# A change to a kernel

A Trainium2 kernel in raw Bass. Each change is traced through the code before it is run; then its result is given, and at the end why.

## The inputs

From the reference program:

~~~python
D_MODEL = 2048
BATCH = 1
SEQ = 256
DEPTH = 1
MLA_HEADS = 16
MLA_QK_DIM = 128
MLA_V_DIM = 128
MLA_Q_RANK = 512
MLA_KV_RANK = 256
IDX_HEADS = 16
IDX_DIM = 64
IDX_TOPK_MAX = 256
Q_BLOCK = 128
GLA_HEADS = 4
GLA_KEY_DIM = D_MODEL // 2
GLA_VAL_DIM = D_MODEL
GLA_GATE_RANK = 16
GLA_GATE_TAU = 16.0
GLA_CHUNK = 64
FFN_HIDDEN = -(-8 * D_MODEL // (3 * 256)) * 256
N_MIXERS = 2
DEEPNORM_ALPHA = (2 * DEPTH) ** 0.25
DEEPNORM_BETA = (8 * DEPTH) ** -0.25
NORM_EPS = 1e-5
kernel_name = "hybrid_dsa_gla_deepnorm"
_drawn_inputs = setup_inputs
def setup_inputs(seed: int = 0) -> dict:
    key = jax.random.key(seed)
    ks = iter(jax.random.split(key, 64))
    def nrm(shape, scale):
        return jax.random.normal(next(ks), shape, jnp.float32) * scale
    def gain(n):
        return 1.0 + nrm((n,), 0.02)
    D, F = D_MODEL, FFN_HIDDEN
    beta = DEEPNORM_BETA
    inp = {"x": nrm((BATCH, SEQ, D), 1.0)}
    inp["l0_w_in"] = nrm((D, MLA_Q_RANK + MLA_KV_RANK + IDX_DIM + IDX_HEADS), D ** -0.5)
    inp["l0_q_norm"] = gain(MLA_Q_RANK)
    inp["l0_kv_norm"] = gain(MLA_KV_RANK)
    inp["l0_w_uq"] = nrm((MLA_Q_RANK, MLA_HEADS * MLA_QK_DIM), MLA_Q_RANK ** -0.5)
    inp["l0_w_qidx"] = nrm((MLA_Q_RANK, IDX_HEADS * IDX_DIM), MLA_Q_RANK ** -0.5)
    inp["l0_w_uk"] = nrm((MLA_HEADS, MLA_QK_DIM, MLA_KV_RANK), MLA_KV_RANK ** -0.5)
    inp["l0_w_uv"] = nrm((MLA_HEADS, MLA_KV_RANK, MLA_V_DIM), MLA_KV_RANK ** -0.5)
    inp["l0_w_out"] = nrm((MLA_HEADS * MLA_V_DIM, D), beta * (MLA_HEADS * MLA_V_DIM) ** -0.5)
    inp["l0_ln1_g"] = gain(D)
    inp["l0_ln1_b"] = nrm((D,), 0.02)
    inp["l0_ffn_gate"] = nrm((D, F), D ** -0.5)
    inp["l0_ffn_up"] = nrm((D, F), D ** -0.5)
    inp["l0_ffn_down"] = nrm((F, D), beta * F ** -0.5)
    inp["l0_ln2_g"] = gain(D)
    inp["l0_ln2_b"] = nrm((D,), 0.02)
    inp["l1_w_in"] = nrm((D, 2 * GLA_KEY_DIM + 2 * GLA_VAL_DIM + GLA_GATE_RANK), D ** -0.5)
    inp["l1_w_gk_up"] = nrm((GLA_GATE_RANK, GLA_KEY_DIM), GLA_GATE_RANK ** -0.5)
    inp["l1_b_gk"] = nrm((GLA_KEY_DIM,), 0.1)
    inp["l1_head_norm"] = gain(GLA_VAL_DIM // GLA_HEADS)
    inp["l1_w_out"] = nrm((GLA_VAL_DIM, D), beta * GLA_VAL_DIM ** -0.5)
    inp["l1_ln1_g"] = gain(D)
    inp["l1_ln1_b"] = nrm((D,), 0.02)
    inp["l1_ffn_gate"] = nrm((D, F), D ** -0.5)
    inp["l1_ffn_up"] = nrm((D, F), D ** -0.5)
    inp["l1_ffn_down"] = nrm((F, D), beta * F ** -0.5)
    inp["l1_ln2_g"] = gain(D)
    inp["l1_ln2_b"] = nrm((D,), 0.02)
    return inp
def setup_inputs(seed=0):
    import zlib
    import numpy as np
    out = dict(_drawn_inputs(seed))
    spreads = {}
    factors = {'l0_q_norm': 5.219,
     'l0_kv_norm': 8.0,
     'l0_ln1_g': 2.674,
     'l0_ln1_b': 2.734,
     'l0_ln2_g': 2.791,
     'l0_ln2_b': 2.75}
    for name, (base, spread) in spreads.items():
        noise = np.random.default_rng([zlib.crc32(name.encode()), seed]).standard_normal(out[name].shape)
        drawn = base * np.exp(spread * noise) if base else spread * noise
        out[name] = __import__('jax').numpy.asarray(drawn.astype(out[name].dtype))
    for name, factor in factors.items():
        out[name] = (out[name] * factor).astype(out[name].dtype)
    return out
~~~

## The kernel

This version passes the check below. Parts that the changes do not touch are left out, as marked.

~~~python
from contextlib import ExitStack
import numpy as np
import concourse.bass as bass
from concourse import mybir
F32 = mybir.dt.float32
F32R = mybir.dt.float32r
ACT = mybir.ActivationFunctionType
ALU = mybir.AluOpType
AX = mybir.AxisListType
P = 128
D = 2048
S = 256
TOK = S // P
KD = D // P
# ... lines 15 to 21 left out
FFN = 5632
KF = FFN // P
# ... lines 24 to 29 left out
KV = KV_RANK // P
# ... lines 31 to 37 left out
RAW_ELEMS = 2048
HALF = RAW_ELEMS // 2
RING = 4
# ... lines 41 to 66 left out
GC = 512
# ... lines 68 to 78 left out
FC = 2 * P
TILES = FFN // FC
TILE_HALVES = KD // 2
GU_EARLY = 5
T1_CHUNKS = (2, 0, 1, 3)
T1_HALVES = (4, 5, 0, 1, 2, 3, 6, 7)
# ... lines 85 to 108 stand in the diff
V_PAIRS = V_FFN + TILE_HALVES + HALVES_1
V_DOWN = V_PAIRS + len(FFN_STEPS)
V_OF = {step: V_PAIRS + n for n, step in enumerate(FFN_STEPS)}
FFN_ENDS = tuple(sorted([V_OF[p, "second", PLAIN - 1] for p in range(PAIRS)]
# ... lines 113 to 115 left out
DOWN_QUADS = (0, 2, 4, 6, 8, 10, 12)
DOWN_PAIRS = 2
B11, B21, B12, B22 = range(4)
S3, S2, S4 = range(3)
T1, T3, T2, T4 = range(4)
Q_BLOCK = (B11, B21, B11, B22, B12, B11, B21)
Q_SUM = {2: T1, 4: T3, 5: T2, 6: T4}
PRODUCTS = 7
FOLDS = 8
REST = ((18, 19), (20, 21)), ((14, 15), (16, 17), (18, 19), (20, 21))
def down_plan():
# ... lines 127 to 130 left out
    for pair in range(DOWN_PAIRS):
        between = [1, 3, 5, 7, 9, 11, 13]
        if pair == 0:
            first = [(tile, slot(pair, "both", (tile,))) for tile in between[:4]]
# ... lines 135 to 138 left out
        steps = []
        for q, (tile, other) in enumerate(zip(DOWN_QUADS, between)):
            b, c = slot(pair, "both", (tile,)), slot(pair, "both", (other,))
            product = [(pair, b, Q_BLOCK[n], 1, ("product", q, n)) for n in range(PRODUCTS)]
# ... lines 143 to 151 left out
DOWN_SLOTS, DOWN_UNITS = down_plan()
RING_BLOCKS = 2 * RING
LAST_LATE = RING
# ... lines 155 to 164 stand in the diff
        places[v], before[v] = at, max(held[x] for x in range(at, at + width))
        held.update((x, v) for x in range(at, at + width))
        at = (at + width) % RING_BLOCKS
    return places, before
PLACES, BEFORE = ring_places()
FREED = {v: min(w for w in BEFORE if BEFORE[w] >= v) for v in range(V_PAIRS, V_DOWN)}
# ... lines 171 to 174 left out
FIRST_REST = tuple(min(u for u, unit in enumerate(DOWN_UNITS) if unit[0] == pair
# ... lines 176 to 188 left out
def layer_kernel(nc, a):
    ctx = ExitStack()
    with ctx:
        def sb(name, shape, dt=F32):
            return ctx.enter_context(nc.sbuf_tensor(name, shape, dt))
        def sem(name):
            return ctx.enter_context(nc.semaphore(name))
        raw = sb("raw", [P, RING, RAW_ELEMS])
# ... lines 197 to 199 left out
        act_t = sb("act_t", [P, KD, 2, S], F32R)
        base_r = nc.sbuf_base
        hid_t = sb("hid_t", [P, KF, 2, S], F32R)
# ... lines 203 to 209 stand in the diff
        diag = sb("diag", [P, P])
        hid = sb("hid", [P, 2, TOK, FC])
        base_t = nc.sbuf_base
# ... lines 213 to 215 left out
        def at(base):
            offset = [base]
            def place(name, shape, dt=F32):
                t = nc.alloc_sbuf_tensor_at(name, shape, dt, offset=offset[0])
                offset[0] += int(np.prod(shape[1:])) * 4
                return t
            return place
        place = at(base_a)
# ... lines 224 to 230 left out
        place = at(base_a)
        in_hi = place("in_hi", [P, IN_RING, IN_COLS], F32R)
        in_lo = place("in_lo", [P, IN_RING, IN_COLS], F32R)
        place = at(base_r)
        held_hi = place("held_hi", [P, IN_HELD, IN_COLS], F32R)
        held_lo = place("held_lo", [P, IN_HELD, IN_COLS], F32R)
        place = at(base_a)
        out_hi = place("out_hi", [P, RING, HALF], F32R)
        out_lo = place("out_lo", [P, RING, HALF], F32R)
        place = at(base_r + HEADS * 2 * S * 4)
        gu_hi = place("gu_hi", [P, GU_EARLY, HALF], F32R)
        gu_lo = place("gu_lo", [P, GU_EARLY, HALF], F32R)
        place = at(base_r)
        down_hi = place("down_hi", [P, RING, HALF], F32R)
        down_lo = place("down_lo", [P, RING, HALF], F32R)
        place = at(base_r)
# ... lines 247 to 252 left out
        place = at(base_r)
        more_hi = place("more_hi", [P, 4, HALF], F32R)
        more_lo = place("more_lo", [P, 4, HALF], F32R)
        place = at(base_r + 2 * IN_HELD * IN_COLS * 4)
# ... lines 257 to 261 left out
        qidx_t = place("qidx_t", [P, IDX_HEADS * IDX_DIM // P, S])
        sq = place("sq", [P, Q_RANK])
        not_causal = place("not_causal", [P, KEYS])
# ... lines 265 to 278 stand in the diff
        ssq = small[:, 0:4]
        rms_v = small[:, 4:8]
        rstd4 = small[:, 8:12]
# ... lines 282 to 290 left out
        acc = ctx.enter_context(nc.psum_tensor("acc", [P, 4, 512], F32))
        tp = ctx.enter_context(nc.psum_tensor("tp", [P, 4, 512], F32))
# ... lines 293 to 303 left out
        hi_done = sem("hi_done")
        lo_done = sem("lo_done")
# ... lines 306 to 361 left out
        blocks_out = nc.dram_tensor("hid_blocks", (P, 4, 8 * 32), F32, kind="Internal").ap()
        ffn_turned = sem("ffn_turned")
# ... lines 364 to 375 stand in the diff
        seeded = sem("seeded")
        y_taken = sem("y_taken")
# ... lines 378 to 391 left out
        block = ctx.enter_context(nc.Block())
# ... lines 393 to 398 left out
        w_gu, w_pairs = a["w_gu"], a["w_pairs"]
        ring_hi, ring_lo = (w[:].rearrange("p r e -> p (r e)") for w in (w_hi, w_lo))
# ... lines 401 to 403 left out
        def used_ffn(i, h):
            n = TILE_HALVES - 1
            return (pe_used, USED_FFN + 3 + n * (i - 1) + h + 1) if h < n else (ffn_full, i + 1)
# ... lines 407 to 412 left out
        def used_step(v):
            if v < V_PAIRS:
                return used_ffn(1, v - V_FFN - TILE_HALVES)
            if v in FFN_ENDS:
                return ffn_full, 2 + FFN_ENDS.index(v)
            return pe_used, USED_PAIRS + v - V_PAIRS + 1 - sum(end < v for end in FFN_ENDS)
        def ring(v, width):
            return slice(PLACES[v] * GC, (PLACES[v] + width) * GC)
        def plain_index(p, tile, n):
            return 2 * PLAIN * (p - 1) + (n if tile == "first" else PLAIN + n)
# ... lines 423 to 434 stand in the diff
            if i == 0:
                return acc[:, 0:2, :]
# ... lines 437 to 454 left out
        def block_of(b, block, width=1):
# ... lines 456 to 470 left out
        def _(sp):
# ... lines 472 to 481 left out
            def rows(dst, first, full):
                for n in range(2):
                    row = a["ln_rows"][first + n:first + n + 1, :].broadcast_to([P, D])
                    sp.dma_start(dst[:, n, :], row).then_inc(full, 16)
            for n in range(2):
                load(R_QIDX + n, (R_QIDX + n) % RING, RAW_ELEMS, a["w_qidx"][n])
            for g in range(GROUPS):
# ... lines 489 to 491 left out
                if g == 0:
                    sp.dma_start(xn[:], a["x"].rearrange("(t p) d -> p t d", p=P)).then_inc(xn_full, 16)
            with sp.Fori(0, COL_GROUPS) as g:
                for j in range(RING):
                    load(R_OUT + RING * g + j, j, RAW_ELEMS,
                         w_out_rows[bass.ds(g * P, P), j * RAW_ELEMS:(j + 1) * RAW_ELEMS])
            sp.wait_ge(pv_full, HEADS)
            rows(ln1_rows, 0, ln1_rows_full)
            def load_tile(i):
# ... lines 501 to 520 stand in the diff
                    sp.wait_ge(lo_done, V_FFN + TILE_HALVES + m + 1)
                else:
                    before = divmod(m - PLAIN_SLOTS, 2 * PLAIN)
                    tile, h = divmod(before[1], PLAIN)
                    sp.wait_ge(lo_done, V_OF[before[0] + 1, ("first", "second")[tile], h] + 1)
                e0 = BLOCKS * RAW_ELEMS + n * HALF
# ... lines 527 to 533 stand in the diff
                    sp.wait_ge(down_lo_done, SLOT_LAST[b - RING] + 1)
                sp.dma_start(raw[:, down_slot(b), :], a["w_down"][b]).then_inc(raw_full[down_slot(b)], 16)
            def blocks_store(p):
                sp.wait_ge(local_done, p + 1)
                if p > 0:
                    sp.wait_ge(ffn_turned, BLOCK_MOVES * p)
                sp.dma_start(blocks_out, local[:].rearrange("p b c i t s -> p b (c i t s)")).then_inc(blocks_stored, 16)
            def blocks_load(p):
                sp.wait_ge(blocks_stored, 16 * (p + 1))
                if p > 0:
                    sp.wait_ge(ffn_lo, p)
                    sp.wait_ge(s_step, 4 * min(p, len(DOWN_QUADS)))
                src = blocks_out.rearrange("(n p) b e -> b p n e", n=4)
                for b in range(4):
                    dst = turned[32 * b:32 * b + 32, :, :, :, :, :].rearrange("p n c i t s -> p n (c i t s)")
                    sp.dma_start(dst, src[b]).then_inc(ffn_turned, 16)
# ... lines 550 to 580 stand in the diff
            for b in range(2, RING):
                load_down(b)
            sp.wait_ge(ffn_full, TILES)
            sp.wait_ge(x1_stored, 16)
            sp.dma_start(x1[:], x1_rows).then_inc(x1_back, 16)
# ... lines 586 to 605 left out
        def _(act):
# ... lines 607 to 632 left out
            def take(m, dst):
                act.wait_ge(acc_full, m + 1)
                src = acc[:, m % 4, :]
                if len(dst.shape) == 3:
                    src = src.rearrange("p (n s) -> p n s", s=S)
# ... lines 638 to 741 left out
            def hi_loop(used, raw_count, half, slot, n=HALF, first=None):
                first = half * n if first is None else first
# ... lines 744 to 772 left out
            def turned_hi(t, n):
                c = T1_CHUNKS[n] if t == 1 else n
                act.wait_ge(xt_full, CHUNKS * t + n + 1)
                src = tp[:, c, :].rearrange("p (k s) -> p k s", s=P)
                act.activation(act_t[:, 4 * c:4 * c + 4, 0, t * P:(t + 1) * P], src, ACT.Copy).then_inc(xt_hi, 1)
# ... lines 778 to 789 left out
            sqrt_step(1, 2)
            for n in range(CHUNKS):
# ... lines 792 to 799 stand in the diff
            def hid_hi(p):
# ... lines 801 to 806 stand in the diff
                hi_loop(used, fills(R_FFN + h // 2) + 1, h % 2, h // 2)
# ... lines 808 to 822 stand in the diff
                    act.wait_ge(t3_done, q + 1)
                elif n == P2:
                    act.wait_ge(part_full(kind)[B21], 16 * p)
                elif n == P3:
                    act.wait_ge(part_full(kind)[B22], 16 * p)
                elif n == P4:
# ... lines 829 to 842 stand in the diff
                        act.wait_ge(raw_full[h // 2], 16 * (fills(R_FFN + h // 2) + 1))
                    act.wait_ge(*used_step(BEFORE[v]))
                    act.activation(ring_hi[:, ring(v, 2)], raw[:, h // 2, h % 2 * HALF:(h % 2 + 1) * HALF],
                                   ACT.Copy).then_inc(hi_done, 1)
                else:
                    m = plain_index(p, kind, n)
                    act.wait_ge(plain_full[m % PLAIN_SLOTS], 16 * (m // PLAIN_SLOTS + 1))
                    act.wait_ge(*used_step(BEFORE[v]))
                    act.activation(ring_hi[:, ring(v, 2)], plain_raw(m), ACT.Copy).then_inc(hi_done, 1)
            def before_hi(v):
                for p in range(1, PAIRS):
# ... lines 854 to 866 stand in the diff
                for i, end in enumerate(FFN_ENDS):
                    if v == FREED[end]:
                        silu_step(1 + i)
            for h in range(HALVES_1):
                hi_1(h)
                if h == 3:
                    silu_step(0)
                    gate_sums_hi()
# ... lines 875 to 880 stand in the diff
                    hid_hi(PAIRS - 2)
                if (kind, n) == ("first", HID_AT) and 2 <= p < len(DOWN_QUADS) + 2:
                    q = p - 2
                    act.wait_ge(s_step, 4 * q + 4)
                    act.activation(s_t[:, q, 0, :, :], s_sum[:, q, 1, :, :], ACT.Copy).then_inc(s_hi, 1)
            def down_hi_unit(u):
                _, b, block, width, what = DOWN_UNITS[u]
                if u == SLOT_FIRST[b]:
                    act.wait_ge(raw_full[down_slot(b)], 16 * down_fill(b))
                if what[0] == "product" and what[2] in Q_SUM:
                    act.wait_ge(t_done, 4 * (len(DOWN_QUADS) * DOWN_UNITS[u][0] + what[1]) + Q_SUM[what[2]] + 1)
                before = BEFORE.get(V_DOWN + u, V_DOWN + FIRST_REST[2] - 1)
                act.wait_ge(*(used_step(before) if before < V_DOWN else used_unit(before - V_DOWN)))
                act.activation(unit_parts(u)[0], block_of(b, block, width), ACT.Copy).then_inc(down_hi_done, 1)
# ... lines 895 to 914 left out
        def _(dve):
# ... lines 916 to 918 left out
            def in_q_hi_step(k):
                raw_, hi_, _ = in_query(k)
# ... lines 921 to 1001 left out
            for n in range(TOPK // 8):
                src = score if n == 0 else work
# ... lines 1004 to 1051 left out
            def lo_loop(v, half, slot, n=HALF, first=None):
                first = half * n if first is None else first
# ... lines 1054 to 1098 left out
            def centre(x, t, c, rows_, scaled):
                part = x[:, t, c * 512:(c + 1) * 512]
                src = acc[:, 3, :] if (t, c) == (1, 3) else part
# ... lines 1102 to 1164 left out
            def turn_hid(p):
# ... lines 1166 to 1168 left out
                dve.wait_ge(y_added, 2 * min(p + 1, PAIRS - 1))
                for i in range(2):
                    dst = local[:, :, i, :, :, :].rearrange("p b c t s -> p t c b s")
                    src = hid[:, i, :, :].rearrange("p t (c b s) -> p t c b s", c=2, b=4)
                    last = dve.transpose(dst, src)
                last.then_inc(local_done, 1)
# ... lines 1175 to 1212 stand in the diff
                        gate_up(1 + i)
# ... lines 1214 to 1220 stand in the diff
            for h in range(HALVES_1):
                lo_loop(V_FFN + TILE_HALVES + h, h % 2, h // 2)
                if h == 3:
                    gate_up(0)
# ... lines 1225 to 1240 stand in the diff
                        hid_lo(p - 2)
                    turn_hid(p - 1)
                if (p, kind, n) == (PAIRS - 1, "second", LAST_HID_AT):
                    hid_lo(PAIRS - 2)
            def down_lo_unit(u):
                _, b, block, width, _ = DOWN_UNITS[u]
                hi_, lo_ = unit_parts(u)
                dve.wait_ge(down_hi_done, u + 1)
                dve.tensor_tensor(lo_, block_of(b, block, width), hi_, ALU.subtract).then_inc(down_lo_done, 1)
# ... lines 1250 to 1337 left out
        def _(pool):
# ... lines 1339 to 1357 left out
            def lo_pool(v):
                pool.wait_ge(hi_done, v + 1)
                pool.wait_ge(lo_done, v)
                w = v % RING
                pool.tensor_tensor(more_lo[:, w, :], raw[:, v // 2 % RING, v % 2 * HALF:(v % 2 + 1) * HALF],
                                   more_hi[:, w, :], ALU.subtract).then_inc(lo_done, 1)
            pool.wait_ge(score_step, 2 * IDX_HEADS)
            for v in MORE:
                lo_pool(v)
            for s in range(POOL_NORM):
                pool.wait_ge(inv_done, s + 1)
# ... lines 1369 to 1377 stand in the diff
                    .then_inc(g_step, 1)
            a11, a12 = x1_t[:, :, 0, 0:P], x1_t[:, :, 1, 0:P]
            a21, a22 = x1_t[:, :, 0, P:S], x1_t[:, :, 1, P:S]
            g_s1, g_s2, g_s3, g_s4 = (g_sum[:, n, :, :] for n in range(4))
            pool.wait_ge(g_step, 2)
            pool.tensor_tensor(g_s1, a21, a22, ALU.subtract).then_inc(g_step, 1)
            pool.tensor_tensor(g_s3, a11, a21, ALU.subtract).then_inc(g_step, 1)
            pool.wait_ge(g_step, 4)
            pool.tensor_tensor(g_s2, g_s1, a11, ALU.subtract).then_inc(g_step, 1)
            pool.wait_ge(g_step, 5)
            pool.tensor_tensor(g_s4, a12, g_s2, ALU.add).then_inc(g_step, 1)
            a11, a12, a21, a22 = (turned[:, :, 0, c, t, :] for t in range(TOK) for c in range(2))
            def factor_sums(q):
                s2, s3, s4 = (s_sum[:, q, 1, n, :].rearrange("p (n s) -> p n s", n=4) for n in (S2, S3, S4))
                pool.wait_ge(ffn_turned, BLOCK_MOVES * (q + 1))
                pool.tensor_tensor(s3, a11, a21, ALU.subtract).then_inc(s_step, 1)
                pool.wait_ge(s_step, 4 * q + 1)
                pool.tensor_tensor(a21, a21, a22, ALU.subtract).then_inc(s_step, 1)
                pool.wait_ge(s_step, 4 * q + 2)
                pool.tensor_tensor(s2, a21, a11, ALU.subtract).then_inc(s_step, 1)
                pool.wait_ge(s_step, 4 * q + 3)
                pool.tensor_tensor(s4, a12, s2, ALU.add).then_inc(s_step, 1)
            def factor_low(q):
# ... lines 1401 to 1415 stand in the diff
        @block.tensor
        def _(pe):
            zeros = nc.const_aps.tensor(0.0, [P, S])
            for _ in range(WARM):
# ... lines 1420 to 1513 left out
            def piece(s, tiles=range(4)):
# ... lines 1515 to 1526 left out
                for t in range(TOK):
                    pe.wait_ge(taken, m + t - 3)
                    steps = [(k, x, wp) for k in range(KV) for x, wp in ((0, hi_), (0, lo_), (1, hi_))]
# ... lines 1530 to 1550 left out
            def product(bank0, t, lhs, k, parts, w, n, start, stop, resumed=False):
# ... lines 1552 to 1572 left out
            def out_k(ks, g):
# ... lines 1574 to 1582 left out
                end = ks[-1] == KD - 1
# ... lines 1584 to 1698 left out
            def half_1(h, cols):
                for n in range(2):
                    for t in range(TOK):
                        for x, part in ((0, ring_hi), (0, ring_lo), (1, ring_hi)):
                            last = pe.matmul(banks_of(1)[:, t, :], act_t[:, 2 * h + n, x, t * P:(t + 1) * P],
                                             part[:, cols][:, n * GC:(n + 1) * GC],
                                             start=((h, n, x) == (0, 0, 0) and part is ring_hi),
# ... lines 1706 to 1714 stand in the diff
                first, second = banks_of(2 * p), banks_of(2 * p + 1)
# ... lines 1716 to 1734 stand in the diff
                        last = pe.matmul(out, factor(q, Q_FACTOR[n], x), part[:, c0:c0 + GC],
                                         start=(start and (q, x) == (0, 0) and part is ring_hi),
                                         stop=((q, x) == (quads[-1], 1)), skip_group_check=not start)
                last.then_inc(pe_used, 1)
            def pair_plain(p, tile, n):
                out = banks_of(2 * p + (tile == "second"))
                v, k0, end = V_OF[p, tile, n], PAIR_K + 2 * n, n == PLAIN - 1
                if (tile, n) == ("first", 0):
                    pe.wait_ge(seeded, 3 * p)
                if (tile, n) == ("second", 0):
                    pe.wait_ge(y_added, 2 * p)
                pe.wait_ge(lo_done, v + 1)
                cols = ring(v, 2)
                for m in range(2):
                    for t in range(TOK):
                        for x, part in ((0, ring_hi), (0, ring_lo), (1, ring_hi)):
                            last = pe.matmul(out[:, t, :], act_t[:, k0 + m, x, t * P:(t + 1) * P],
                                             part[:, cols][:, m * GC:(m + 1) * GC], start=False,
                                             stop=(end and (m, x) == (1, 1)), skip_group_check=True)
                last.then_inc(*((ffn_full, 1) if end else (pe_used, 1)))
            first_tile()
            for h in range(HALVES_1):
# ... lines 1757 to 1763 stand in the diff
                    half_1(HALVES_1 + n - 1, ring(V_OF[p, kind, n], 2))
                else:
                    pair_plain(p, kind, n)
            begun = {}
            def multiply(u, bank, name, lhs, cols, end):
                hi_, lo_ = unit_parts(u)
                group = (DOWN_UNITS[u][0], name)
                first = begun.setdefault(group, u)
# ... lines 1772 to 1792 left out
            def down_waits(u):
                pair, _, _, _, what = DOWN_UNITS[u]
# ... lines 1795 to 1833 left out
def kernel(**inputs):
# ... lines 1835 to 1852 left out
    quads = later[:, :, :, 0:PAIR_K].reshape(PAIRS - 1, 2, P, BLOCKS, 2, 2 * FC).transpose(0, 2, 3, 1, 4, 5)
# ... lines 1854 to 1878 left out
~~~

## The check

Each version is built for the chip and then run in the instruction-level simulator with its race detector on. The run must end, and the outputs must be finite and agree with the reference within bounds. A version can fail by a data race, a semaphore race, a deadlock, NaN or inf, wrong values, a read of memory that it has not written, or a refusal by the build. The simulator fills memory that was never written with NaN and refuses most reads of bytes that still belong to an earlier tile.

## Change 1, to the kernel above

~~~diff
--- before.py
+++ after.py
@@ -85,24 +85,25 @@
 USED_FFN = KD - 1 + (OUT_HALVES - 1) * COL_GROUPS
 USED_DOWN = USED_FFN + 3 + (TILE_HALVES - 1) * (TILES - 1)
 PAIRS = TILES // 2
-BLOCKS = 3
+BLOCKS = 4
 PAIR_K = 2 * BLOCKS
 PLAIN = (KD - PAIR_K) // 2
 PLAIN_SLOTS = 4
 P1, P5, P6, P7, P2, P3, P4 = range(7)
 def ffn_sequence():
     steps = []
+    def both(p, *products):
+        return [(p, kind, product) for product in products for kind in ("left", "right")]
     for p in range(1, PAIRS):
-        for product, end in zip((P1, P5, P6, P7), range(1, PLAIN)):
-            steps += [(p, "two", product), (p, "third", product), (p - 1, "second", end)]
-        steps += [(p, part, product) for product in (P2, P3) for part in ("two", "third")]
-        steps += [(p, "first", 0), (p, "two", P4), (p, "third", P4)]
+        for product, end in zip((P1, P5, P6), range(1, PLAIN)):
+            steps += both(p, product) + [(p - 1, "second", end)]
+        steps += both(p, P7, P2, P3) + [(p, "first", 0)] + both(p, P4)
         steps += [(p, "first", n) for n in range(1, PLAIN)] + [(p, "second", 0)]
     steps += [(PAIRS - 1, "second", n) for n in range(1, PLAIN)]
     return tuple(steps)
 FFN_STEPS = ffn_sequence()
 HID_AT = 1
-LAST_HID_AT = 4
+LAST_HID_AT = 3
 BLOCK_MOVES = 4 * 16
 V_FFN = 2 * R_FFN
 HALVES_1 = TILE_HALVES - PLAIN + 1
@@ -155,10 +156,10 @@
 LAST_TURN = 5
 LAST_HID = 13
 def ring_places():
-    widths = [1 if kind == "third" else 2 for _, kind, _ in FFN_STEPS]
+    widths = [2 for _ in FFN_STEPS]
     widths += [unit[3] for unit in DOWN_UNITS[:len(DOWN_UNITS) - LAST_LATE]]
-    at, places, before = 0, {}, {}
-    held = {x: V_PAIRS - RING + x // 2 for x in range(RING_BLOCKS)}
+    at, places, before = HALVES_1 % RING * 2, {}, {}
+    held = {2 * (h % RING) + x: V_PAIRS - HALVES_1 + h for h in range(HALVES_1 - RING, HALVES_1) for x in range(2)}
     for v, width in enumerate(widths, V_PAIRS):
         if at + width > RING_BLOCKS:
             at = 0
@@ -203,7 +204,7 @@
         base_x = nc.sbuf_base
         xn = sb("xn", [P, TOK, D])
         sb("s_rest", [P, len(DOWN_QUADS) * 2 * 3 * P + 2 * 4 * 2 * P - TOK * D])
-        s_gate = nc.alloc_sbuf_tensor_at("s_gate", [P, 2, 4, 2, P], F32R, offset=base_x)
+        s_23 = nc.alloc_sbuf_tensor_at("s_23", [P, 2, 2, BLOCKS, P], F32R, offset=base_x)
         s_t = nc.alloc_sbuf_tensor_at("s_t", [P, len(DOWN_QUADS), 2, 3, P], F32R, offset=base_x + 2 * 4 * 2 * P * 4)
         s_sum = nc.alloc_sbuf_tensor_at("s_sum", [P, len(DOWN_QUADS), 2, 3, P], F32, offset=base_x + 2 * 4 * 2 * P * 4)
         ident = sb("ident", [P, P])
@@ -265,14 +266,15 @@
         masked = place("masked", [P, P])
         rms_g = place("rms_g", [P, KQ + KV])
         ln1_rows = at(base_r + (KF * 2 * S - 2 * D) * 4)("ln1_rows", [P, 2, D])
-        place = at(base_r + (KF * 2 * S - 2 * D) * 4)
-        s_third = place("s_third", [P, 2, 4, P], F32R)
-        third_raw = place("third_raw", [P, RAW_ELEMS])
+        place = at(base_r + (KF * 2 * S - 3 * D) * 4)
+        raw_b = place("raw_b", [P, 2, RAW_ELEMS])
+        s_4 = place("s_4", [P, 2, BLOCKS, P], F32R)
         y_s = nc.alloc_sbuf_tensor_at("y_s", [P, 2 * FC], F32, offset=base_r + KF * 2 * S * 4 - 8 * P * 4)
         local = place("local", [P, 4, 2, 2, TOK, 32])
-        x1_t = at(base_r)("x1_t", [P, BLOCKS, 2, S])
-        g_sum = nc.alloc_sbuf_tensor_at("g_sum", [P, 4, BLOCKS, P], F32, offset=base_t - TOK * FC * 4)
-        quad_1 = at(base_r + RAW_ELEMS * 4)("quad_1", [P, BLOCKS, RAW_ELEMS])
+        place = at(base_r)
+        x1_t = place("x1_t", [P, BLOCKS, 2, S])
+        quad_a = place("quad_a", [P, 2, RAW_ELEMS])
+        g_sum = place("g_sum", [P, 4, BLOCKS, P])
         place = at(base_a)
         x1 = place("x1", [P, TOK, D])
         ln2_rows = place("ln2_rows", [P, 2, D])
@@ -364,12 +366,12 @@
         ffn_hi = sem("ffn_hi")
         ffn_lo = sem("ffn_lo")
         plain_full = [sem(f"plain_full{i}") for i in range(PLAIN_SLOTS)]
-        two_full = [sem(f"two_full{i}") for i in range(4)]
-        third_full = [sem(f"third_full{i}") for i in range(4)]
+        left_full = [sem(f"left_full{i}") for i in range(4)]
+        right_full = [sem(f"right_full{i}") for i in range(4)]
         g_step = sem("g_step")
         g_hi = sem("g_hi")
         g_lo = sem("g_lo")
-        t1_done = sem("t1_done")
+        t1_full = {kind: sem("t1_full_" + kind) for kind in ("left", "right")}
         t2_done = sem("t2_done")
         t3_done = sem("t3_done")
         t4_done = sem("t4_done")
@@ -423,12 +425,17 @@
         def plain_raw(m):
             n = m % PLAIN_SLOTS
             return raw[:, n // 2, n % 2 * HALF:(n % 2 + 1) * HALF]
-        def two(p, block):
-            return (quad_1[:, 0:2, :] if p == 1 else raw[:, 2:4, :])[:, :, block * GC:(block + 1) * GC]
-        def third(p, block):
-            return (quad_1[:, 2, :] if p == 1 else third_raw[:])[:, block * GC:(block + 1) * GC]
+        def part_of(p, kind, block):
+            pair = raw_b if kind == "right" else quad_a if p == 1 else raw[:, 2:4, :]
+            return pair[:, :, block * GC:(block + 1) * GC]
+        def part_src(p, kind, part):
+            src = w_pairs[p - 1][:, 0:BLOCKS * RAW_ELEMS].rearrange("p (q e) -> p q e", q=BLOCKS)
+            q = 0 if kind == "left" else 2
+            return src[:, q:q + 2, part * GC:(part + 1) * GC]
         def part_full(kind):
-            return two_full if kind == "two" else third_full
+            return left_full if kind == "left" else right_full
+        def s1_place(x):
+            return act_t[:, 0:PAIR_K, x, P:S].rearrange("p (q k) s -> p q k s", k=2)[:, :, 0, :]
         def by_quad(w):
             return w.rearrange("p (q e) -> p q e", q=2)
         def banks_of(i):
@@ -501,20 +508,17 @@
                 for j in range(RING):
                     load(R_FFN + RING * i + j, j, RAW_ELEMS, w_gu[i][:, j * RAW_ELEMS:(j + 1) * RAW_ELEMS])
             def load_part(p, kind, part):
-                if p == 1:
+                if p == 1 and kind == "left":
                     sp.wait_ge(acc_full, M_OUT + COL_GROUPS)
-                elif p == 2:
+                elif p == 1:
+                    sp.wait_ge(*used_ffn(0, TILE_HALVES - 2))
+                elif p == 2 and kind == "left":
                     sp.wait_ge(lo_done, V_OF[0, "second", PLAIN - 1] + 1)
-                elif part == B11:
-                    sp.wait_ge(t4_done, 2 * (p - 2) + (1 if kind == "two" else 2))
+                elif part == B12:
+                    sp.wait_ge(t4_done, 2 * (p - 2) + (1 if kind == "left" else 2))
                 else:
-                    sp.wait_ge(lo_done, V_OF[p - 1, kind, {B12: P7, B22: P3, B21: P4}[part]] + 1)
-                src = w_pairs[p - 1][:, 0:BLOCKS * RAW_ELEMS].rearrange("p (q e) -> p q e", q=BLOCKS)
-                src = src[:, :, part * GC:(part + 1) * GC]
-                if kind == "two":
-                    sp.dma_start(two(p, part), src[:, 0:2, :]).then_inc(two_full[part], 16)
-                else:
-                    sp.dma_start(third(p, part), src[:, 2, :]).then_inc(third_full[part], 16)
+                    sp.wait_ge(lo_done, V_OF[p - 1, kind, {B11: P7, B22: P3, B21: P4}[part]] + 1)
+                sp.dma_start(part_of(p, kind, part), part_src(p, kind, part)).then_inc(part_full(kind)[part], 16)
             def load_plain(p, n):
                 m = 2 * PLAIN * (p - 1) + n
                 if m < PLAIN_SLOTS:
@@ -527,7 +531,7 @@
                 sp.dma_start(plain_raw(m), w_pairs[p - 1][:, e0:e0 + HALF]).then_inc(plain_full[m % PLAIN_SLOTS], 16)
             def load_down(b):
                 if b < 2:
-                    sp.wait_ge(lo_done, V_OF[PAIRS - 1, "two", P4] + 1)
+                    sp.wait_ge(lo_done, V_OF[PAIRS - 1, "left", P4] + 1)
                 elif b < RING:
                     sp.wait_ge(lo_done, V_OF[PAIRS - 1, "second", PLAIN - 3 + 2 * (b - 2)] + 1)
                 else:
@@ -550,31 +554,28 @@
             x1_rows = a["out"].rearrange("(t p) d -> p t d", p=P)
             load_tile(0)
             for part in (B11, B12, B22, B21):
-                load_part(1, "two", part)
+                load_part(1, "left", part)
             load_tile(1)
             sp.wait_ge(x1_done, TOK * CHUNKS)
             sp.dma_start(x1_rows, xn[:]).then_inc(x1_stored, 16)
             for part in (B11, B12, B22, B21):
-                load_part(1, "third", part)
+                load_part(1, "right", part)
             for n in range(PLAIN_SLOTS):
                 load_plain(1, n)
             for p in range(1, PAIRS):
                 for n in range(PLAIN_SLOTS if p == 1 else 0, 2 * PLAIN):
-                    if p < PAIRS - 1 and n == 3 or (p, n) == (1, PLAIN_SLOTS):
-                        load_part(p + 1, "two", B12)
-                        load_part(p + 1, "third", B12)
-                    if p < PAIRS - 1 and n == 4:
-                        for part in (B11, B22):
-                            load_part(p + 1, "two", part)
-                            load_part(p + 1, "third", part)
+                    if p < PAIRS - 1 and n == PLAIN_SLOTS:
+                        for part in (B11, B12, B22):
+                            load_part(p + 1, "left", part)
+                            load_part(p + 1, "right", part)
                     load_plain(p, n)
                     if p > 1 and n == 1:
                         blocks_load(p - 2)
                     if n in (PLAIN, PLAIN + 1) and p == PAIRS - 1:
                         load_down(n - PLAIN)
                     if n == PLAIN_SLOTS and p < PAIRS - 1:
-                        load_part(p + 1, "two", B21)
-                        load_part(p + 1, "third", B21)
+                        load_part(p + 1, "left", B21)
+                        load_part(p + 1, "right", B21)
                     if n == PLAIN_SLOTS + 2:
                         blocks_store(p - 1)
             blocks_load(PAIRS - 2)
@@ -792,8 +793,6 @@
                 turned_hi(1, n)
             def silu_step(i):
                 act.wait_ge(ffn_full, i + 1)
-                if i == 1:
-                    act.wait_ge(g_lo, 1)
                 if i > 1:
                     act.wait_ge(local_done, i // 2)
                 act.activation(hid[:, i % 2, :, :], banks_of(i)[:, :, 0:FC], ACT.Silu).then_inc(ffn_sig, 1)
@@ -801,6 +800,8 @@
                 act.wait_ge(ffn_turned, BLOCK_MOVES * (p + 1))
                 if p < len(DOWN_QUADS):
                     act.wait_ge(s_step, 4 * p + 2)
+                if p >= PAIRS - 3:
+                    act.wait_ge(lo_done, V_OF[PAIRS - 1, "right", P4] + 1)
                 act.activation(hid_blocks(p, 0), turned_blocks, ACT.Copy).then_inc(ffn_hi, 1)
             def hi_1(h):
                 used = used_ffn(0, h + RING) if h < RING else used_ffn(1, h - RING)
@@ -808,15 +809,17 @@
             def gate_sums_hi():
                 act.wait_ge(x1_stored, 16)
                 act.wait_ge(g_step, 6)
-                act.activation(s_gate[:, 0, :, :, :], g_sum[:, :, 0:2, :], ACT.Copy)
-                act.activation(s_third[:, 0, :, :], g_sum[:, :, 2, :], ACT.Copy).then_inc(g_hi, 1)
-            SOURCE = {P1: B11, P5: B11, P6: B11, P7: B12, P2: B21, P3: B22, P4: B21}
+                act.activation(s_23[:, 0, :, :, :], g_sum[:, 1:3, :, :], ACT.Copy)
+                act.activation(s_4[:, 0, :, :], g_sum[:, 3, :, :], ACT.Copy).then_inc(g_hi, 1)
+            def s1_hi():
+                act.activation(s1_place(0), g_sum[:, 0, :, :], ACT.Copy).then_inc(g_hi, 1)
+            SOURCE = {P1: B11, P5: B12, P6: B12, P7: B11, P2: B21, P3: B22, P4: B21}
             def sum_wait(p, kind, n):
-                q = 2 * (p - 1) + (kind == "third")
+                q = 2 * (p - 1) + (kind == "right")
                 if n == P1:
                     act.wait_ge(part_full(kind)[B11], 16 * p)
                 elif n == P5:
-                    act.wait_ge(t1_done, q + 1)
+                    act.wait_ge(t1_full[kind], 16 * p)
                 elif n == P6:
                     act.wait_ge(t2_done, q + 1)
                 elif n == P7:
@@ -829,14 +832,11 @@
                     act.wait_ge(t4_done, q + 1)
             def hi_step(p, kind, n):
                 v = V_OF[p, kind, n]
-                if kind in ("two", "third"):
+                if kind in ("left", "right"):
                     sum_wait(p, kind, n)
                     act.wait_ge(*used_step(BEFORE[v]))
-                    if kind == "two":
-                        act.activation(by_quad(ring_hi[:, ring(v, 2)]), two(p, SOURCE[n]), ACT.Copy)\
-                           .then_inc(hi_done, 1)
-                    else:
-                        act.activation(ring_hi[:, ring(v, 1)], third(p, SOURCE[n]), ACT.Copy).then_inc(hi_done, 1)
+                    act.activation(by_quad(ring_hi[:, ring(v, 2)]), part_of(p, kind, SOURCE[n]), ACT.Copy)\
+                       .then_inc(hi_done, 1)
                 elif p == 0:
                     h = HALVES_1 + n - 1
                     if h % 2 == 0:
@@ -854,13 +854,13 @@
                     first, second = banks_of(2 * p), banks_of(2 * p + 1)
                     for n, dst, sign in ((P1, first[:, 0, :], 1.0), (P6, second[:, 0, :], -1.0),
                                          (P7, first[:, 1, :], 1.0)):
-                        if v == FREED[V_OF[p, "third", n]]:
+                        if v == FREED[V_OF[p, "right", n]]:
                             if n == P1:
                                 act.wait_ge(ffn_hid, 2 * p - 1)
-                            act.wait_ge(*used_step(V_OF[p, "third", n]))
+                            act.wait_ge(*used_step(V_OF[p, "right", n]))
                             act.activation(dst, second[:, 1, :], ACT.Copy, scale=sign).then_inc(seeded, 1)
-                    if v == V_OF[p, "two", P4]:
-                        act.wait_ge(*used_step(V_OF[p, "third", P5]))
+                    if v == V_OF[p, "left", P4]:
+                        act.wait_ge(*used_step(V_OF[p, "right", P5]))
                         if p > 1:
                             act.wait_ge(blocks_stored, 16 * (p - 1))
                         act.activation(y_s[:], tp[:, 2, :], ACT.Copy).then_inc(y_taken, 1)
@@ -875,6 +875,9 @@
             for p, kind, n in FFN_STEPS:
                 before_hi(V_OF[p, kind, n])
                 hi_step(p, kind, n)
+                if (p, kind, n) == (0, "second", 1):
+                    act.wait_ge(*used_ffn(1, PAIR_K // 2 - 1))
+                    s1_hi()
                 if (kind, n) == ("first", HID_AT) and p > 1:
                     hid_hi(p - 2)
                 if (p, kind, n) == (PAIRS - 1, "second", LAST_HID_AT):
@@ -1175,38 +1178,30 @@
             def hid_lo(p):
                 dve.wait_ge(ffn_hi, p + 1)
                 dve.tensor_tensor(hid_blocks(p, 1), turned_blocks, hid_blocks(p, 0), ALU.subtract).then_inc(ffn_lo, 1)
-            LOW_OF = {P1: B11, P5: B11, P6: B11, P7: B12, P2: B21, P3: B22, P4: B21}
+            LOW_OF = {P1: B11, P5: B12, P6: B12, P7: B11, P2: B21, P3: B22, P4: B21}
             def lo_step(p, kind, n):
                 v = V_OF[p, kind, n]
                 dve.wait_ge(hi_done, v + 1)
-                if kind == "two":
+                if kind in ("left", "right"):
                     cols = ring(v, 2)
-                    dve.tensor_tensor(by_quad(ring_lo[:, cols]), two(p, LOW_OF[n]), by_quad(ring_hi[:, cols]),
-                                      ALU.subtract).then_inc(lo_done, 1)
-                elif kind == "third":
-                    cols = ring(v, 1)
-                    dve.tensor_tensor(ring_lo[:, cols], third(p, LOW_OF[n]), ring_hi[:, cols],
+                    dve.tensor_tensor(by_quad(ring_lo[:, cols]), part_of(p, kind, LOW_OF[n]), by_quad(ring_hi[:, cols]),
                                       ALU.subtract).then_inc(lo_done, 1)
                 else:
                     cols, h = ring(v, 2), HALVES_1 + n - 1
                     src = plain_raw(plain_index(p, kind, n)) if p > 0 else \
                         raw[:, h // 2, h % 2 * HALF:(h % 2 + 1) * HALF]
                     dve.tensor_tensor(ring_lo[:, cols], src, ring_hi[:, cols], ALU.subtract).then_inc(lo_done, 1)
-            def sum_1(p, kind):
-                part = two if kind == "two" else third
-                dve.wait_ge(part_full(kind)[B12], 16 * p)
-                dve.tensor_tensor(part(p, B11), part(p, B11), part(p, B12), ALU.add).then_inc(t1_done, 1)
+            def sum_2(p, kind):
+                b12 = part_of(p, kind, B12)
+                dve.wait_ge(part_full(kind)[B22], 16 * p)
+                dve.tensor_tensor(b12, b12, part_of(p, kind, B22), ALU.add).then_inc(t2_done, 1)
             def sum_3(p, kind):
-                part = two if kind == "two" else third
-                dve.wait_ge(part_full(kind)[B22], 16 * p)
-                dve.tensor_tensor(part(p, B12), part(p, B12), part(p, B22), ALU.add).then_inc(t3_done, 1)
-            def sum_2(p, kind):
-                part = two if kind == "two" else third
-                dve.tensor_tensor(part(p, B11), part(p, B11), part(p, B22), ALU.add).then_inc(t2_done, 1)
+                b11 = part_of(p, kind, B11)
+                dve.wait_ge(t2_done, 2 * (p - 1) + (1 if kind == "left" else 2))
+                dve.tensor_tensor(b11, part_of(p, kind, B12), b11, ALU.subtract).then_inc(t3_done, 1)
             def sum_4(p, kind):
-                part = two if kind == "two" else third
-                dve.wait_ge(t2_done, 2 * (p - 1) + (1 if kind == "two" else 2))
-                dve.tensor_tensor(part(p, B21), part(p, B11), part(p, B21), ALU.add).then_inc(t4_done, 1)
+                b21 = part_of(p, kind, B21)
+                dve.tensor_tensor(b21, part_of(p, kind, B12), b21, ALU.add).then_inc(t4_done, 1)
             def before_lo(v):
                 for i, end in enumerate(FFN_ENDS):
                     if v == FREED[end]:
@@ -1214,7 +1209,7 @@
             def add_y(p):
                 second = banks_of(2 * p + 1)
                 dve.wait_ge(y_taken, p)
-                dve.wait_ge(*used_step(V_OF[p, "third", P3]))
+                dve.wait_ge(*used_step(V_OF[p, "right", P3]))
                 dve.tensor_tensor(second[:, 0, :], y_s[:], second[:, 0, :], ALU.add).then_inc(y_added, 1)
                 dve.wait_ge(seeded, 3 * p)
                 dve.tensor_tensor(second[:, 1, :], y_s[:], second[:, 1, :], ALU.subtract).then_inc(y_added, 1)
@@ -1225,16 +1220,13 @@
             for p, kind, n in FFN_STEPS:
                 before_lo(V_OF[p, kind, n])
                 lo_step(p, kind, n)
-                if (kind, n) == ("third", P1):
-                    sum_1(p, "two")
-                    sum_1(p, "third")
-                if (kind, n) == ("second", 1) and p < PAIRS - 1:
-                    sum_3(p + 1, "two")
-                    sum_3(p + 1, "third")
-                if n == P5 and kind in ("two", "third"):
-                    sum_2(p, kind)
-                if n == P2 and kind in ("two", "third"):
-                    sum_4(p, kind)
+                if kind in ("left", "right"):
+                    if n == P5:
+                        sum_2(p, kind)
+                    if n == P6:
+                        sum_3(p, kind)
+                    if n == P2:
+                        sum_4(p, kind)
                 if (kind, n) == ("first", HID_AT):
                     add_y(p)
                     if p > 1:
@@ -1369,9 +1361,14 @@
                 for t, cols, n in blocks:
                     pool.tensor_scalar(prob[:, s % 3, cols], prob[:, s % 3, cols],
                                        row_inv[:, (s + 1) % 2, t:t + 1], None, ALU.mult).then_inc(prob_done, 1)
+            def add_t1(p, kind):
+                pool.wait_ge(part_full(kind)[B12], 16 * p)
+                pool.dma_start(part_of(p, kind, B12), part_src(p, kind, B11), accum_op=ALU.add).then_inc(t1_full[kind], 16)
             first_k = act_t[:, 0:PAIR_K, :, :].rearrange("p (q k) x s -> p q k x s", q=BLOCKS)
             pool.wait_ge(acc_full, M_OUT + COL_GROUPS)
             for t in range(TOK):
+                if t == 1:
+                    add_t1(1, "left")
                 pool.wait_ge(xt_lo, CHUNKS * t + (T1_CHUNKS.index(1) if t == 1 else 1) + 1)
                 cols = slice(t * P, (t + 1) * P)
                 pool.tensor_tensor(x1_t[:, :, :, cols], first_k[:, :, :, 0, cols], first_k[:, :, :, 1, cols], ALU.add)\
@@ -1401,15 +1398,21 @@
                 pool.wait_ge(s_hi, q + 1)
                 pool.tensor_tensor(s_t[:, q, 1, :, :], s_sum[:, q, 1, :, :], s_t[:, q, 0, :, :],
                                    ALU.subtract).then_inc(s_lo, 1)
+            add_t1(1, "right")
             pool.wait_ge(g_hi, 1)
-            pool.tensor_tensor(s_gate[:, 1, :, :, :], g_sum[:, :, 0:2, :], s_gate[:, 0, :, :, :], ALU.subtract)
-            pool.tensor_tensor(s_third[:, 1, :, :], g_sum[:, :, 2, :], s_third[:, 0, :, :], ALU.subtract)\
-                .then_inc(g_lo, 1)
+            pool.tensor_tensor(s_23[:, 1, :, :, :], g_sum[:, 1:3, :, :], s_23[:, 0, :, :, :], ALU.subtract)
+            pool.tensor_tensor(s_4[:, 1, :, :], g_sum[:, 3, :, :], s_4[:, 0, :, :], ALU.subtract).then_inc(g_lo, 1)
+            pool.wait_ge(g_hi, 2)
+            pool.tensor_tensor(s1_place(1), g_sum[:, 0, :, :], s1_place(0), ALU.subtract).then_inc(g_lo, 1)
             for p in range(1, PAIRS):
-                if 0 <= p - 2 < len(DOWN_QUADS):
-                    factor_low(p - 2)
-                if p - 1 < len(DOWN_QUADS):
-                    factor_sums(p - 1)
+                q = p - 2
+                if 0 <= q < len(DOWN_QUADS):
+                    factor_sums(q)
+                if p < PAIRS - 1:
+                    add_t1(p + 1, "left")
+                    add_t1(p + 1, "right")
+                if 0 <= q < len(DOWN_QUADS):
+                    factor_low(q)
             pool.wait_ge(xt_full, TOK * CHUNKS)
             pool.affine_select(out=ident[:], in_=ident[:], compare_op=ALU.not_equal, fill=-1.0, base=0,
                                pattern=[[-1, P]], channel_multiplier=1).then_inc(ident_done, 1)
@@ -1706,9 +1709,10 @@
                                              stop=((h, n, x) == (TILE_HALVES - 1, 1, 1)))
                 last.then_inc(*((pe_used, 1) if h < TILE_HALVES - 1 else (ffn_full, 1)))
             def factor(q, what, x):
+                if what == "s1":
+                    return act_t[:, 2 * q, x, P:S]
                 if what[0] == "s":
-                    n = int(what[1]) - 1
-                    return s_gate[:, x, n, q, :] if q < 2 else s_third[:, x, n, :]
+                    return s_4[:, x, q, :] if what == "s4" else s_23[:, x, int(what[1]) - 2, q, :]
                 t, k = int(what[1]) - 1, int(what[2]) - 1
                 return act_t[:, 2 * q + k, x, t * P:(t + 1) * P]
             def pair_product(p, kind, n):
@@ -1716,19 +1720,19 @@
                 out = {P1: second[:, 1, :], P5: tp[:, 2, :], P6: second[:, 1, :], P7: second[:, 1, :],
                        P2: first[:, 0, :], P3: second[:, 0, :], P4: first[:, 1, :]}[n]
                 v = V_OF[p, kind, n]
-                start = n in (P1, P5) and kind == "two"
-                if kind == "two":
+                start = n in (P1, P5) and kind == "left"
+                if kind == "left":
                     if n == P1:
                         pe.wait_ge(ffn_hid, max(1, 2 * p - 2))
                     if n == P5:
-                        pe.wait_ge(g_lo, 1)
+                        pe.wait_ge(g_lo, 2)
                         if p > 1:
                             pe.wait_ge(y_taken, p - 1)
                     if n in (P2, P7, P4):
                         pe.wait_ge(seeded, 3 * p - 2 + (P2, P7, P4).index(n))
                 pe.wait_ge(lo_done, v + 1)
-                quads = (0, 1) if kind == "two" else (2,)
-                cols = ring(v, len(quads))
+                quads = (0, 1) if kind == "left" else (2, 3)
+                cols = ring(v, 2)
                 for q in quads:
                     for x, part in ((0, ring_hi), (0, ring_lo), (1, ring_hi)):
                         c0 = cols.start + (q - quads[0]) * GC
@@ -1757,7 +1761,7 @@
                 pe.wait_ge(lo_done, V_FFN + TILE_HALVES + h + 1)
                 half_1(h, slice(h % RING * HALF, (h % RING + 1) * HALF))
             for p, kind, n in FFN_STEPS:
-                if kind in ("two", "third"):
+                if kind in ("left", "right"):
                     pair_product(p, kind, n)
                 elif p == 0:
                     pe.wait_ge(lo_done, V_OF[p, kind, n] + 1)
~~~

### Trace

1. Hunks in order.
- Constants: BLOCKS=4, so PAIR_K=8, PLAIN=4, HALVES_1=5. A new step order gives 22 steps per pair. LAST_HID_AT=3.
- `ring_places`: every width is 2, with new start and `held` values.
- `s_gate` becomes `s_23`, and `s_third` becomes `s_4`. `third_raw` and `quad_1` become `raw_b` and `quad_a`. `g_sum` moves to base_r.
- Semaphores: `left_full`, `right_full` and `t1_full` are new, and `t1_done` goes.
- `part_of`, `part_src` and `s1_place` are new.
- SP: `load_part` waits, `load_down` waits and the load order change.
- ACT: silu loses its `g_lo` wait, `hid_hi` gains one, and `s1_hi` and the SOURCE table are new.
- DVE: the T sums are rebuilt.
- Pool: T1 comes from accumulating DMAs, and the factor order changes.
- PE: `factor`, `g_lo` 2 and quads (2,3).

2. Layout, in floats from base_r (hid_t holds 22528).
- `x1_t` 0..2048, `quad_a` 2048..6144, `g_sum` 6144..8192.
- `raw_b` 16384..20480, `s_4` 20480..21504, `local` 21504..22528. `y_s` is at 21504, as before.
- `s_23` takes 2·2·4·128=2048, exactly up to `s_t`.

3. Does `raw_b` hit older data? `gu_hi` starts at 8192 and `gu_lo` covers 13312..18432, so gu_lo slots 3 and 4 overlap it. Right loads of pair 1 first do `sp.wait_ge(*used_ffn(0, TILE_HALVES - 2))`, which is pe_used ≥ USED_FFN+3. T1_HALVES puts halves 0..5 before 6, and matmuls complete in program order, so those five early halves are spent. The increments in `first_tile` are left out; `hi_1(2)` relies on the same value. `ln1_rows` (18432..22528) is covered by the earlier `x1_done` wait on SP. `s_4` is written after `x1_stored`.

4. `hid_hi(p)` presumably writes 2048p..2048p+2048 (`hid_blocks` is left out). Pairs 8 and 9 land on `raw_b`. The new wait `lo_done, V_OF[PAIRS - 1, "right", P4] + 1` is past the last read. hid_hi(8) is issued at (10,first,1), after hi of right P4, so no cycle forms. Pair 1 lands on `quad_a` at p=3, long after pair 1's conversions, through `used_step`. Pair 3 lands on `g_sum`, after g_lo gated PE.

5. Removed silu wait on g_lo: it guarded `g_sum` lying inside `hid`. `g_sum` no longer lies there, and its new area is free after the `acc_full` wait on Pool.

6. The sums. T1 = B12+B11 sits in B12. `sum_2` makes T2=T1+B22 in B12. `sum_3` makes T3=T2−B11=B12+B22 in B11. `sum_4` makes T4=T2+B21. Algebraically these equal the old ones. SOURCE and LOW_OF follow: P5,P6→B12, P7→B11. Overwrites: `sum_2` follows lo(P5), which waited for hi(P5). `sum_3` follows lo(P6), and B11 was last read at P1. `sum_4` follows lo(P2). The same-engine read of T2 has `dve.wait_ge(t2_done, ...)`; left gives 2(p-1)+1 and right gives +2, matching the issue order.

7. Accumulating DMA. `add_t1` waits `part_full(kind)[B12], 16*p`, the full count. ACT waits t1_full 16p, and DVE then waits hi_done. No other access overlaps it. It is issued from Pool with fp32 on both sides, and the Trainium skill's DMA page ties accumulate to SWDGE. Its DRAM source is an input; B11 in SBUF is not touched.

8. Reloads for pair p+1. B12 waits t4_done (last reader `sum_4`); B11 waits lo P7; B22 waits lo P3, after `sum_2`; B21 waits lo P4, after `sum_4`. Left of p=2 moves to raw slots 2,3, freed by (0,second,3), i.e. h=7. Right of p=2, B12, waits t4_done 2. Each is sufficient.

9. S1 overwrites act_t[2q, x, P:S], the A21 block. Who still reads it? Tile 1 halves 0..3 read k 0..7. `act.wait_ge(*used_ffn(1, PAIR_K // 2 - 1))` is half 3. Plain steps read k≥8, and Pool read `first_k` before g_step 2. The products printed need A11, A12, A22 and S; Q_FACTOR is left out, and the Winograd form has no bare A21. The low part is written after g_hi 2, and PE waits g_lo 2 at left P5. ACT issues `s1_hi` after (0,second,1), which precedes P5, so nothing blocks it.

10. Ring. at=2; held gives slot 0→V_PAIRS-1 (h=4), slot 1→V_PAIRS-4 (h=1). The first step takes slot 1 after half 1. Every later FFN step frees four steps on. 10·22+3=223 steps, 2+446=448, so down units start at 0.

11. Seeding, pair positions: P1 0,1; P5 3,4; P6 6,7; P7 9,10; P2 11,12; P3 13,14; first0 15; P4 16,17; second0 21. Could P6 accumulate into second[:,1] before the P1 copy? The copy stands before hi at position 5. PE's P6 waits lo of position 6, hence a later ACT instruction, and the ACT queue is strict FIFO. The P6 copy is before hi 11, needs used 7, and P7 waits seeded 3p-1. The P7 copy is before hi 14, needs used 10; first0 waits 3p. No circle.

12. Bank release: (p-1,first,3) is at 20 and frees at position 2 of the next pair, before ACT's ffn_hid 2p-1 wait at 5. (p-1,second,3) at 8 frees at 12, before the next pair but one needs it. y: taken before position 16, added at 18, read by second0 at 21.

13. SP and Pool liveness. At p=1, n=4: parts of pair 2, needing P7, t4 and P3 of pair 1; plains 0..3 are already there. Then plain 4 is loaded before B21 waits on P4. The blocks store for 0 at n=6 needs turn_hid(0) at (1,first,1). Pool p=1 adds T1(2); p=2 waits for blocks_load(0), issued at SP p=2, n=1, then adds T1(3), then factor_low(0). T1(3) waits on pair 2's t4, which needs no s_lo. Middle p=5: factor_sums(3) waits blocks_load(3) at SP p=5, n=1, whose plain waits for (4,second,1); that needs only P1 of pair 5. Last: T1(10) at p=9, where q=7 skips sums. hid_hi(9) at (10,second,3) needs blocks_load(9), after the loop, whose store needs (10,first,1). It proceeds.

14. Down loads: b=0,1 wait left P4; b=2→second 1, b=3→second 3, matching plain slots 0,1 and 2,3. Host `quads` uses BLOCKS and gives part index 2·tile+k, matching B11,B21,B12,B22.

15. No fault is found. The riskiest access is the right-half load into `raw_b` over `gu_lo`, closed by the `used_ffn(0, TILE_HALVES - 2)` wait. Next is S1 over A21, closed by `used_ffn(1, PAIR_K // 2 - 1)`. The forecast is that the version passes, with residual doubt in the left-out `first_tile` and down plan.

Verdict before the run: it passes the check (chance of passing: 80 in 100).

### Result

The version passed the check. It also gave the right result on a Trainium2 chip.

## Why change 1 passed

A near version failed with a data race:

~~~text
RaceCondition: Single-core race (core 0)
WRITE(hid_t) without proper synchronization with prior op READ(raw_b_87) which is DVE instruction #644, but this WRITE is only synchronized with DVE instructions through #641.
Prior Instruction I-3874 : DVE TensorTensor wait:S[hi_done]>=301 out=[dt.float32r@w_lo_set:[[4096, 128], [1, 1024]]] in=[dt.float32@raw_b_87_set+512:[[4096, 128], [2048, 2], [1, 512]], dt.float32r@w_hi_set:[[4096, 128], [1, 1024]]] op=AluOpType.subtract  update:S[lo_done]++1
[cut]
~~~

From that version to this one:

~~~diff
--- before.py
+++ after.py
@@ -801,4 +801,6 @@
                 if p < len(DOWN_QUADS):
                     act.wait_ge(s_step, 4 * p + 2)
+                if p >= PAIRS - 3:
+                    act.wait_ge(lo_done, V_OF[PAIRS - 1, "right", P4] + 1)
                 act.activation(hid_blocks(p, 0), turned_blocks, ACT.Copy).then_inc(ffn_hi, 1)
             def hi_1(h):
~~~

The easiest place to break is `raw_b`, laid over the tail of `hid_t`. It spans floats 16384 to 20480 from `base_r`. At 2048 floats a pair, the likely layout since `hid_blocks` is not printed, pairs 8 and 9 land there. ACT issues `hid_hi(8)` at (10, first, 1), right after the conversion at position 18 of that pair. That conversion's `used_step(BEFORE[v])` reaches back four steps, to position 14, right P3. Right P4's low part, which reads `raw_b`, is position 17.

The near version differs only by lacking `act.wait_ge(lo_done, V_OF[PAIRS - 1, "right", P4] + 1)` under `if p >= PAIRS - 3:`. Its message fits: the WRITE of `hid_t` is ordered only through DVE #641, while the read is #644. Positions 14 to 17 are four consecutive DVE subtractions, so #641 would be P3 and #644 P4. The read starts at `raw_b` +512, block B21, P4's source. The printed message does not name the writing instruction, but the added wait guards only `hid_hi(8)` and later calls. `hid_hi(9)` follows the conversion of (10, second, 3), whose own ring wait already reaches past P4, so the write is `hid_hi(8)`.

The deciding rule is the message's: a write must be synchronized with the earlier read of the same bytes. The added wait does this. It cannot lock up, because ACT has already issued the P4 conversion that DVE needs.

The trace in hindsight. Step 4 decided it: it put pairs 8 and 9 on `raw_b`, quoted the new wait and ruled out a cycle. Two steps are inexact. Step 1 says that in `ring_places` every width is 2; the FFN steps all have that width, but the down units keep `unit[3]`. Step 5 says `g_sum` was "lying inside `hid`": the old tile held 4·3·128 = 1536 floats from 512 floats before `base_t`, so only 512 lay in `hid`. The conclusions of both stand.

Step 15 ranked the load over `gu_lo` riskiest and left this overlay out; the near run shows this one fails without its wait. Step 3 rested on the left-out `first_tile`, step 9 on the left-out `Q_FACTOR`, step 4 on `hid_blocks`, and step 14 on `down_slot`. The pass upholds all four for the simulator and this input, and the right chip result agrees.

To carry over. When a staging buffer is laid over a later result's area, check that the first write of that result waits for the buffer's last reader on every engine; a ring wait reaching four steps back does not cover a reader one step back.
